# A change to a kernel

A Trainium2 kernel in raw Bass. Each change is traced through the code before it is run; then its result is given, and at the end why.

## The inputs

From the reference program:

~~~python
D_MODEL = 1024
BATCH = 1
SEQ = 1024
DEPTH = 1
CTX_LEN = 256
GRID_W = 64
N_MIXERS = 4
GROUP_WIDTH = D_MODEL // N_MIXERS
HEAD_DIM = 64
N_HEADS = GROUP_WIDTH // HEAD_DIM
CHUNK = 64
CONV_K = 3
GLA_GATE_RANK = 16
GLA_GATE_NORM = 16.0
RWKV_DECAY_RANK = 32
RWKV_A_RANK = 32
RWKV_G_RANK = 64
RWKV_GN_EPS = 64e-5
SSM_STATE = 128
SSM_GROUPS = 2
SSM_HPG = N_HEADS // SSM_GROUPS
SSM_XBC = GROUP_WIDTH + 2 * SSM_GROUPS * SSM_STATE
N_EXPERTS = 64
TOP_K = 8
EXPERT_DIM = 256
SHARED_DIM = 256
ROUTED_SCALE = 2.5
MOE_BLOCK = 128
RMS_EPS = 1e-6
IN_SPLITS = (
    GROUP_WIDTH, GROUP_WIDTH, GROUP_WIDTH, GROUP_WIDTH, GLA_GATE_RANK, GLA_GATE_RANK,
    GROUP_WIDTH, GROUP_WIDTH, GROUP_WIDTH, RWKV_DECAY_RANK, RWKV_DECAY_RANK, RWKV_A_RANK, RWKV_G_RANK,
    GROUP_WIDTH, SSM_XBC, N_HEADS, N_HEADS,
    3 * GROUP_WIDTH, GROUP_WIDTH, N_HEADS, N_HEADS, N_HEADS, N_HEADS,
)
IN_WIDTH = sum(IN_SPLITS)
kernel_name = "hymba_style_bidir_hybrid_moe_block"
~~~

The reference program's inputs, by name, type and shape:

~~~text
x: float32 [1, 1024, 1024]
c: float32 [1, 1024]
ctx: float32 [1, 256, 1024]
c_ctx: float32 [1024]
norm1_g: float32 [1, 1024]
norm2_g: float32 [1, 1024]
w_mod: float32 [1, 1024, 6144]
b_mod: float32 [1, 6144]
w_in: float32 [1, 1024, 4056]
w_out: float32 [1, 1024, 1024]
gla_gate_w2: float32 [1, 2, 16, 256]
gla_gate_b: float32 [1, 2, 256]
gla_norm_g: float32 [1, 256]
rwkv_w_w2: float32 [1, 2, 32, 256]
rwkv_w0: float32 [1, 2, 256]
rwkv_a_w2: float32 [1, 32, 256]
rwkv_a0: float32 [1, 256]
rwkv_g_w2: float32 [1, 64, 256]
rwkv_k_k: float32 [1, 256]
rwkv_k_a: float32 [1, 256]
rwkv_r_k: float32 [1, 4, 64]
rwkv_ln_g: float32 [1, 256]
rwkv_ln_b: float32 [1, 256]
ssm_conv_w: float32 [1, 3, 3, 768]
ssm_conv_b: float32 [1, 768]
ssm_A_log: float32 [1, 2, 4]
ssm_dt_bias: float32 [1, 2, 4]
ssm_D: float32 [1, 4]
ssm_norm_g: float32 [1, 256]
dn_conv_w: float32 [1, 3, 3, 768]
dn_A_log: float32 [1, 2, 4]
dn_dt_bias: float32 [1, 2, 4]
dn_norm_g: float32 [1, 256]
router_w: float32 [1, 1024, 64]
router_bias: float32 [1, 64]
exp_w_gate: float32 [1, 64, 1024, 256]
exp_w_up: float32 [1, 64, 1024, 256]
exp_w_down: float32 [1, 64, 256, 1024]
sh_w_gate: float32 [1, 1024, 256]
sh_w_up: float32 [1, 1024, 256]
sh_w_down: float32 [1, 256, 1024]
final_norm_g: float32 [1024]
~~~

## The kernel

This version passes the check below. Parts that the changes do not touch are left out, as marked.

~~~python
import concourse.bass as bass
from concourse import mybir
from contextlib import ExitStack
F32 = mybir.dt.float32
I32 = mybir.dt.int32
U32 = mybir.dt.uint32
ALU = mybir.AluOpType
ACT = mybir.ActivationFunctionType
AX = mybir.AxisListType
P = 128
D = 1024
KC = D // P
SEQ, CTX = 1024, 256
XT, CT = SEQ // P, CTX // P
# ... lines 15 to 22 left out
NE, TOPK, ED = 64, 8, 256
SUB = 4
BR = P // SUB
NSUB = (SEQ * TOPK + NE * (BR - 1)) // BR
NBLK = -(-NSUB // (2 * SUB)) * 2
NTAB = -(-NBLK * SUB // P)
RING = 3
DRING = 5
# ... lines 31 to 37 left out
        self.arena, self.at = arena, at
    def take(self, *shape):
        n = 1
        for s in shape:
            n *= s
        view = self.arena[:, self.at:self.at + n]
        self.at += n
        assert self.at <= self.arena.shape[1], ("SBUF is full", self.at)
        if len(shape) == 2:
            view = view.rearrange("p (a b) -> p a b", a=shape[0])
        elif len(shape) == 3:
            view = view.rearrange("p (a b c) -> p a b c", a=shape[0], b=shape[1])
        elif len(shape) == 4:
            view = view.rearrange("p (a b c d) -> p a b c d", a=shape[0], b=shape[1], c=shape[2])
        return view
def hold(eng, sem, value):
    eng.wait_ge(sem, value)
    if not isinstance(value, int):
        eng.nop(nofuse=True)
class Chain:
    def __init__(self, eng, sem):
        self.eng, self.sem, self.n, self.shift = eng, sem, 0, 0
# ... lines 60 to 141 left out
def front(nc, k, ctx, cr, x, ctx_in, c, c_ctx, w_mod, b_mod, norm1_g):
    sem = lambda n: ctx.semaphore(n)
# ... lines 144 to 151 left out
    W = cr.take(2, KC, D)
# ... lines 153 to 159 left out
    ps = k.ps
# ... lines 161 to 298 left out
def gla(nc, k, ctx, cr, w_in, gate_w2, gate_b, norm_g, ahead):
    sem = lambda n: ctx.semaphore("gla_" + n)
# ... lines 301 to 310 left out
    S, SM, tmp, tmp2 = cr.take(2, 2, 2 * HD), cr.take(2, 2, HD), cr.take(2, 2, HD), cr.take(2, 2, HD)
# ... lines 312 to 314 left out
    W = W0, cr.take(KC, 2 * GW)
    next_gain, next_dt, next_w = ahead
    pad, next_in = sem("next_dt_w_padded"), sem("next_weights_loaded")
# ... lines 318 to 333 left out
    score, update, masked, middle, state, result, result_out, vch = (sem("scores"), sem("updates"), sem("masked"),
                                                                     sem("middle_state"), sem("state"), sem("result"),
                                                                     sem("result_out"), sem("dve_chain"))
# ... lines 337 to 351 left out
        at = GW if (g == 0 and t < CT) else 0
        return g, t, slice(at, at + width), slice(g * 2 * GW + at, g * 2 * GW + at + width), width
    with nc.Block() as block:
        @block.sync
        def _(sp):
# ... lines 357 to 368 left out
            for n in range(2):
                at = C_XBC + 384 * n
                sp.dma_start(next_w[n], view[:, :, at:at + 384]).then_inc(next_in, 16)
            sp.dma_start(next_gain, norm_g[0:1, :].to_broadcast([P, GW])).then_inc(next_in, 16)
            sp.wait_ge(pad, 1)
            sp.dma_start(next_dt[:, :, 0:2 * NH], view[:, :, C_DT:C_DT + 2 * NH]).then_inc(next_in, 16)
            sp.wait_ge(next_in, 64)
# ... lines 376 to 384 left out
        def _(pe):
# ... lines 386 to 447 left out
            def turn(i, d):
                pe.wait_ge(scaled, 2 * i + d + 1)
                for n in range(4):
                    last = nc.tensor.transpose(pt[d][:, n * P:(n + 1) * P], QK[:, i % 2, d, n * P:(n + 1) * P],
                                               k.ident)
                last.then_inc(qk_turned, 1)
# ... lines 454 to 640 left out
class GatedPost:
# ... lines 642 to 644 left out
        self.O, self.G = left
# ... lines 646 to 656 left out
    def gate(self, act):
        self.nc.scalar.activation(self.G, self.G, ACT.Silu).then_inc(self.silu, 1)
    def part(self, w, h):
        return w.rearrange("p (q m) -> p m q", m=KC)[:, 4 * h:4 * h + 4, :]
    def turn(self, pe, bank):
        pe.wait_ge(self.mod.rows_out, 1)
        for m in range(4):
            last = self.nc.tensor.transpose(bank[:, m * P:(m + 1) * P], self.mod.R[:, m * P:(m + 1) * P], self.k.ident)
        last.then_inc(self.turned, 1)
    def rows(self, dve, chain):
# ... lines 667 to 676 left out
        nc.vector.tensor_tensor(Y, Y, self.G, ALU.mult).then_inc(self.ready, 1)
# ... lines 678 to 689 left out
def mamba(nc, k, ctx, cr, w_in, conv_w, conv_b, a_log, dt_bias, d_skip, norm_g, y_dram, c, w_mod, b_mod, norm2_g,
          left, high, own, spare, ahead):
    sem = lambda n: ctx.semaphore("ssm_" + n)
# ... lines 693 to 697 left out
    cr = Carve(cr.arena, high)
# ... lines 699 to 701 left out
    TAPS = 60
    WR, WC = cr.take(P), cr.take(TAPS)
# ... lines 704 to 725 left out
    with nc.Block() as block:
# ... lines 727 to 743 left out
        def _(pe):
# ... lines 745 to 750 left out
            def turn(t):
                if t == 0:
                    pe.wait_ge(csilu, 4)
                    pe.wait_ge(taps_out, 1)
                    pe.wait_ge(v_ready, 1)
                if t >= 4:
                    pe.wait_ge(t_out, t - 3)
                for m in range(4):
                    last = nc.tensor.transpose(k.ps[4 + t % 4][:, m * P:(m + 1) * P], C[:, m, t * P:(t + 1) * P], k.ident)
                last.then_inc(tr, 1)
            for p, (m, (a, w)) in enumerate(mains):
# ... lines 762 to 774 left out
                if m == 2 and mains[p + 1][0] == 3:
                    pe.wait_ge(done, p + 1)
                    pe.sem_inc(xb_used, 1)
# ... lines 778 to 795 left out
        def _(act):
# ... lines 797 to 810 left out
            def gated(pair):
                act.wait_ge(acc, pair + 1)
                lo = CTX if pair == 2 else 0
                for ct in (2 * pair, 2 * pair + 1):
                    nc.scalar.activation(C[:, ct, lo:], C[:, ct, lo:], ACT.Silu, bias=WC[:, 54 + ct:55 + ct]).then_inc(
# ... lines 816 to 836 left out
        def _(dve):
# ... lines 838 to 861 left out
            nc.vector.tensor_copy(WC, k.ps[6][:, 0:TAPS]).then_inc(taps_out, 1)
            dve.wait_ge(taps_out, 1)
            for pair in range(3):
# ... lines 865 to 867 left out
                convolved(nc, chain, U, C, WC, (2 * pair, 2 * pair + 1), 6, CTX if pair == 2 else 0).then_inc(acc, 1)
    cr = Carve(cr.arena, top)
# ... lines 870 to 875 left out
    S, tmp, tmp2 = cr.take(2, GW), cr.take(2, GW), cr.take(2, GW)
    next_gain, next_skip, next_ba, next_w = ahead
    next_pad, next_in = sem("next_ba_w_padded"), sem("next_weights_loaded")
# ... lines 879 to 888 left out
    with nc.Block() as block:
        @block.sync
        def _(sp):
            for n in range(2):
                at = D_QKV + 384 * n
                sp.dma_start(next_w[n], view[:, :, at:at + 384]).then_inc(next_in, 16)
            for n, s_ in enumerate((2, 5)):
                sp.dma_start(k.gate[n], b_mod[0:1, s_ * D:(s_ + 1) * D].to_broadcast([P, D])).then_inc(next_in, 16)
            sp.dma_start(next_gain, norm_g[0:1, :].to_broadcast([P, GW])).then_inc(next_in, 16)
            sp.dma_start(next_skip, d_skip[0:1, :].to_broadcast([P, NH])).then_inc(next_in, 16)
            sp.wait_ge(next_pad, 1)
            sp.dma_start(next_ba[:, :, 0:16], view[:, :, D_BA:D_BA + 16]).then_inc(next_in, 16)
            sp.wait_ge(next_in, 112)
# ... lines 902 to 1112 left out
class Solve:
# ... lines 1114 to 1196 left out
    def vector(self, dve, what, p):
        Y = self.Y[:, p % 2]
        flat = lambda b: b.rearrange("p x j -> p (x j)")
        turn = lambda dst, src: self.nc.vector.transpose(flat(dst), flat(src))
# ... lines 1201 to 1204 left out
        if what == "turn":
            turn(self.M, self.N0[:, p % 2]).then_inc(self.turned, 1)
            dve.wait_ge(self.turned, p + 1)
            self.nc.vector.tensor_tensor(Y, self.M, each(self.c.ident, 8), ALU.add).then_inc(self.begun, 1)
        elif what in ("square", "fourth"):
            if what == "square":
                dve.wait_ge(self.begun, p + 1)
            for n in range(2):
                self.act_done(dve, p, f"{what}{n}")
                turn(self.M[:, 4 * n:4 * n + 4], self.N[:, 4 * n:4 * n + 4]).then_inc(self.dve_s, 1)
# ... lines 1215 to 1222 left out
        elif what == "t32":
            self.dve_done(dve, p, "y8")
            turn(self.X, Y).then_inc(self.dve_s, 1)
        elif what == "y32":
            add("y32")
            self.dve_done(dve, p, "y32")
            turn(self.X, Y).then_inc(self.dve_s, 1)
# ... lines 1230 to 1234 left out
        last = nc.vector.tensor_scalar(C[:, ct, lo:], U[:, ct, lo:], WC[:, 4 * n_ct + ct:4 * n_ct + ct + 1], None, ALU.mult)
# ... lines 1236 to 1252 left out
NCH = 2 * NT
def deltanet(nc, k, ctx, cr, w_in, conv_w, a_log, dt_bias, y_dram, c, w_mod, left, high, own,
             spare, O, GZ, next_low):
    sem = lambda n: ctx.semaphore("dn_" + n)
# ... lines 1257 to 1260 left out
    BETA, G, TOT, LK, LQ = cr.take(NCH, 2, 2), cr.take(NCH, 2, 2), cr.take(NCH, 2, 2), cr.take(NCH, 2), cr.take(NCH, 2)
    A1, B, Q, CA, CQ, CK, GL = (cr.take(NCH, 2, 2) for _ in range(7))
    keep = cr.at
    cr = Carve(cr.arena, high[0])
# ... lines 1265 to 1268 left out
    cr = Carve(cr.arena, high[1])
    TAPS = 54
    WR, WC = cr.take(P), cr.take(TAPS)
# ... lines 1272 to 1275 left out
    mod = LateModulation(nc, k, sem, [spare.take(2, D) for _ in range(2)], cr, (2, 5), c, w_mod, 6)
# ... lines 1277 to 1294 left out
    with nc.Block() as block:
# ... lines 1296 to 1312 left out
        def _(pe):
# ... lines 1314 to 1349 left out
            for p, (m, (a, w)) in enumerate(mains):
# ... lines 1351 to 1358 left out
                if p + 1 < len(mains) and m == 2 and mains[p + 1][0] == 3:
                    pe.wait_ge(done, p + 1)
                    pe.sem_inc(qk_used, 1)
# ... lines 1362 to 1467 left out
        def _(dve):
# ... lines 1469 to 1504 left out
            nc.vector.tensor_copy(WC, k.ps[6][:, 0:TAPS]).then_inc(taps_out, 1)
# ... lines 1506 to 1513 left out
            for pair in range(2):
                dve.wait_ge(out, ends[pair])
                convolved(nc, chain, U, C, WC, (2 * pair, 2 * pair + 1), 6, CTX if pair == 0 else 0).then_inc(acc, 1)
# ... lines 1517 to 1530 left out
            convolved(nc, chain, U, C, WC, (4, 5), 6, 0).then_inc(acc, 1)
# ... lines 1532 to 1534 left out
    cr = Carve(cr.arena, keep)
    next_in = sem("next_weights_loaded")
# ... lines 1537 to 1540 left out
    S, t1, t2, RHS, UU, TQ = (cr.take(4, HD) for _ in range(6))
# ... lines 1542 to 1555 left out
    with nc.Block() as block:
        @block.sync
        def _(sp):
            for at, w, to in ((B_WL, 64, 0), (B_GL, 64, 64), (B_WL + 64, 32, 128)):
                sp.dma_start(next_low[:, :, to:to + w], view[:, :, at:at + w]).then_inc(next_in, 16)
            sp.wait_ge(next_in, 48)
# ... lines 1562 to 1729 left out
        def _(dve):
# ... lines 1731 to 1777 left out
            def result(p, u):
# ... lines 1779 to 1788 left out
                else:
                    dve.sem_inc(o_done, 1)
# ... lines 1791 to 1822 left out
class TurnedPost:
# ... lines 1824 to 1849 left out
    def turn(self, pe, n, bank):
        if n == 0:
            pe.wait_ge(self.ready, 1)
        else:
            pe.wait_ge(self.yr, n)
        q, h = n // 2, n % 2
        for c in range(8):
            for a in range(2):
                r = half(a)
                last = self.nc.tensor.matmul(bank[r, c * HD:(c + 1) * HD], self.O[r, h * 8 + c, q], self.k.ident[r, r],
                                             start=True, stop=True)
        last.then_inc(self.tr, 1)
# ... lines 1862 to 1868 left out
def rwkv(nc, k, ctx, cr, low, w_in, w_w2, w0, a_w2, a0, g_w2, k_k, k_a, r_k, ln_g, ln_b, yT_dram, w_out, WO, left,
         dn_norm_g, dn_yT_dram):
    sem = lambda n: ctx.semaphore("rwkv_" + n)
# ... lines 1872 to 1876 left out
    W = [Carve(cr.arena, cr.at - 4 * TOK).take(KC, 384)]
# ... lines 1878 to 2110 left out
    cr = Carve(cr.arena, top)
# ... lines 2112 to 2115 left out
    S, t1 = (lo.take(4, HD) for _ in range(2))
# ... lines 2117 to 2139 left out
    with nc.Block() as block:
# ... lines 2141 to 2303 left out
        def _(dve):
# ... lines 2305 to 2338 left out
            def result(p, u):
# ... lines 2340 to 2352 left out
                else:
                    dve.sem_inc(o_done, 1)
# ... lines 2355 to 2366 left out
    cr = Carve(cr.arena, free_later)
# ... lines 2368 to 2370 left out
    cr = Carve(cr.arena, top - 3 * 2 * TOK)
# ... lines 2372 to 2457 left out
def mixed_out(nc, k, ctx, cr, x, W, y_dram, yT_dram, xn_dram, X1, HT):
    sem = lambda n: ctx.semaphore("mix_" + n)
    y_in, x_in = [sem("y_even"), sem("y_odd")], [sem("x_even"), sem("x_odd")]
    yt, mm, xt = sem("y_turned"), sem("product_done"), sem("xn_turned")
    ya, yd, x1, sq, xn, ha, hd, st, vch = (sem("yT_by_act"), sem("yT_by_dve"), sem("x1_ready"), sem("squares"),
                                           sem("xn_ready"), sem("h_by_act"), sem("h_by_dve"), [sem("xn_even_stored"), sem("xn_odd_stored")],
                                           sem("chain"))
# ... lines 2465 to 2472 left out
    ps = k.ps
    result = lambda t, half: ps[(2 if t % 2 == 0 else 6) + half][:, :]
    with nc.Block() as block:
        @block.sync
        def _(sp):
# ... lines 2478 to 2481 left out
            for t in range(XT):
# ... lines 2483 to 2490 left out
                if t >= 1:
                    sp.wait_ge(xn, t)
                    sp.dma_start(xn_dram[(t - 1) * P:t * P, :], XN[:, (t - 1) % 2]).then_inc(st[(t - 1) % 2], 16)
            sp.wait_ge(xn, XT)
            sp.dma_start(xn_dram[(XT - 1) * P:XT * P, :], XN[:, (XT - 1) % 2]).then_inc(st[(XT - 1) % 2], 16)
# ... lines 2496 to 2498 left out
        def _(pe):
            def turn(t):
                pe.wait_ge(y_in[t % 2], 16 * (t // 2 + 1))
                if t >= 1:
                    pe.wait_ge(ya, t)
                    pe.wait_ge(yd, t)
                for c in range(KY):
                    last = nc.tensor.transpose(ps[c // 2][:, (c % 2) * P:(c % 2 + 1) * P],
                                               Y[:, t % 2, c * P:(c + 1) * P], k.ident)
                last.then_inc(yt, 1)
# ... lines 2509 to 2537 left out
        def _(act):
# ... lines 2539 to 2544 left out
            for t in range(XT + 1):
                if t + 1 < XT:
                    turned(t + 1)
                if t >= 1:
# ... lines 2549 to 2552 left out
                    nc.scalar.activation(junk[:, u % 2], X1[:, u], ACT.Square, accum_out=ss[:, u % 2]).then_inc(sq, 1)
# ... lines 2554 to 2560 left out
        def _(dve):
# ... lines 2562 to 2568 left out
            for t in range(XT + 1):
                if t + 1 < XT:
                    turned(t + 1)
                if t >= 1:
                    u = t - 1
                    dve.wait_ge(mm, u + 1)
                    for half in range(2):
                        c = slice(half * 512, (half + 1) * 512)
                        last = nc.vector.tensor_tensor(X1[:, u, c], result(u, half), k.gate[0][:, c], ALU.mult)
                    chain(last)
                    dve.wait_ge(x_in[u % 2], 16 * (u // 2 + 1))
                    nc.vector.tensor_tensor(X1[:, u], X1[:, u], X[:, u % 2], ALU.add).then_inc(x1, 1)
                    dve.wait_ge(sq, u + 1)
                    chain(nc.vector.tensor_scalar(rs[:, u % 2], ss[:, u % 2], 1.0 / D, RMS_EPS, ALU.mult, ALU.add))
                    rsqrt(nc, chain, rs[:, u % 2], ri[:, u % 2], rt)
                    if u >= 2:
                        dve.wait_ge(st[u % 2], 16 * (u // 2))
                        dve.wait_ge(xt, u - 1)
                    nc.vector.tensor_scalar(XN[:, u % 2], X1[:, u], ri[:, u % 2], None, ALU.mult).then_inc(xn, 1)
                    dve.wait_ge(xt, u + 1)
                    for c in range(KC // 2, KC):
                        last = nc.vector.tensor_scalar(HT[:, c, u * P:(u + 1) * P],
                                                       ps[5][:, (c - 4) * P:(c - 3) * P], k.mul_col[1][0][:, c:c + 1],
# ... lines 2592 to 2598 stand in the diff
                                 sem("hidden_ready"), sem("chain"))
    st = sem("base_stored")
# ... lines 2601 to 2606 stand in the diff
    SC, SB = cr.take(XT, NE), cr.take(XT, NE)
    RW, RB = cr.take(KC, NE), cr.take(NE)
    WG, WU = cr.take(KC, ED), cr.take(KC, ED)
# ... lines 2610 to 2612 left out
    M, W, RK, DS, R, SEL, RNK, TOT = (cr.take(XT, NE) for _ in range(8))
# ... lines 2614 to 2616 left out
    blk, nb_le, bx = cr.take(NTAB), cr.take(NTAB, NE), cr.take(3, NTAB)
    nb_4, step_4 = cr.take(NTAB, NE), cr.take(NE)
    TK, CI, BI = cr.take(XT).bitcast(I32), cr.take(P).bitcast(I32), cr.take(NTAB).bitcast(I32)
# ... lines 2620 to 2626 stand in the diff
    ps = k.ps
    with nc.Block() as block:
        @block.gpsimd
        def _(pool):
            nc.gpsimd.iota(TK, [[P, XT]], base=0, channel_multiplier=1).then_inc(tok, 1)
            nc.gpsimd.iota(BI, [[P, NTAB]], base=0, channel_multiplier=1).then_inc(tok, 1)
            nc.gpsimd.iota(CI, [[1, P]], base=0, channel_multiplier=0).then_inc(tok, 1)
            nc.gpsimd.memset(IDX, 0).then_inc(cleared, 1)
# ... lines 2635 to 2640 stand in the diff
            sp.dma_start(RB, router_b[0:1, :].to_broadcast([P, NE])).then_inc(b_in, 16)
            sp.dma_start(WG, kc(wg[0])).then_inc(gu_in, 16)
# ... lines 2643 to 2652 stand in the diff
            def gate_up(n, b, W):
                f, a = n // 2, (n % 2) * 512
                for c in range(KC):
                    last = nc.tensor.matmul(ps[b + 2 * (n % 2)][:, :], W[:, c, f::2], HT[:, c, a:a + 512],
                                            start=(c == 0), stop=(c == KC - 1))
                return last
# ... lines 2659 to 2671 left out
            gate_up(0, 1, WG)
            pe.wait_ge(m_ready, 1)
            nc.tensor.matmul(ps[5][:, :], k.gt, flat(M), start=True, stop=True)
            nc.tensor.matmul(ps[6][:, :], k.ones, flat(M), start=True, stop=True).then_inc(cum, 1)
            gate_up(0, 2, WU).then_inc(up, 1)
# ... lines 2677 to 2682 stand in the diff
            for n in range(3):
# ... lines 2684 to 2696 stand in the diff
                for t in range(lo, hi):
                    act.wait_ge(blocks_hot, t + 1)
                    nc.scalar.activation(OH_B[:, t % HOT], OH_B[:, t % HOT], ACT.Copy, scale=TOK_F[:, t:t + 1]).then_inc(
                        ids_hot, 1)
# ... lines 2701 to 2706 left out
            for n in range(4):
                act.wait_ge(up, n + 1)
                if n >= 2:
# ... lines 2710 to 2717 stand in the diff
            TT, TS, STT = nc.vector.tensor_tensor, nc.vector.tensor_scalar, nc.vector.scalar_tensor_tensor
            def gated(n):
                f, a = n // 2, (n % 2) * 512
# ... lines 2721 to 2725 left out
            def hot_rows(lo, hi):
                for t in range(lo, hi):
                    if t >= HOT:
                        dve.wait_ge(placed, t - HOT + 1)
                    TT(OH_B[:, t % HOT], each(COUNT[:, 0:NBLK], TOPK), over(BF[:, t], NBLK), ALU.is_equal).then_inc(
                        blocks_hot, 1)
                    TT(OH_R[:, t % HOT], each(COUNT, TOPK), over(RF[:, t], P), ALU.is_equal).then_inc(rows_hot, 1)
# ... lines 2733 to 2764 left out
            for s in range(TOPK):
# ... lines 2766 to 2776 left out
            nc.vector.tensor_copy(DST, DF)
            dve.wait_ge(ids, 2)
            gated(1)
            hot_rows(0, HOT)
            chain(TT(W, SC, M, ALU.mult))
            chain(nc.vector.tensor_reduce(den, W, AX.X, ALU.add))
# ... lines 2783 to 2791 stand in the diff
            chain(nc.vector.memset(step, 1.0))
            chain(nc.vector.memset(step[:, RING - 1::RING], 1.0 - RING))
            for g in range(NTAB):
# ... lines 2795 to 2798 left out
            chain(nc.vector.memset(step_4[:, DRING - 1::DRING], 1.0 - DRING))
# ... lines 2800 to 2803 left out
            chain(TS(up_to, END, 1.0 / SUB, 0.5 - 0.5 / SUB, ALU.mult, ALU.add))
            chain(TS(SEL[:, 0], END, 1.0 / SUB, 0.5 + 0.5 / SUB, ALU.mult, ALU.add))
            rounded(up_to)
            rounded(SEL[:, 0])
# ... lines 2808 to 2821 stand in the diff
        self.half = t + off // 2 if off // 2 else t
        self.q = off % 2
    @classmethod
    def at(cls, n):
        return cls(0, n)
def experts(nc, k, ctx, cr, wg, wu, wd, xn_dram, y_dram, TAB, END, IDX, base_dram, hid_dram, sh_down):
    sem = lambda n: ctx.semaphore("exp_" + n)
    two = lambda n: [sem(n + "_even"), sem(n + "_odd")]
    loaded = [sem(f"gate_up_in_slot{r}") for r in range(RING)]
    down_in = [sem(f"down_in_slot{r}") for r in range(DRING)]
    arrived, down_arrived = sem("gates_arrived"), sem("downs_arrived")
    idx, g_in, st = sem("index_ready"), two("rows_gathered"), two("y_stored")
# ... lines 2834 to 2837 left out
    lo_d, hi_d, lo_a, hi_a = (sem("low_chunks_by_dve"), sem("high_chunks_by_dve"), sem("low_chunks_by_act"),
                              sem("high_chunks_by_act"))
    dcopy = sem("downs_copied")
# ... lines 2841 to 2848 stand in the diff
    gates_of = lambda e: WGU[:, e % RING].rearrange("p g c n -> p (g c n)")
    downs_of = lambda e: WD[:, e % DRING].rearrange("p f n -> p (f n)")
    late_in = sem("combining_loaded")
    tiles = [downs_of(e)[:, h * D:(h + 1) * D] for e in (NE - 5, NE - 4, NE - 3) for h in range(2)]
    tiles += [gates_of(NE - 2)[:, h * D:(h + 1) * D] for h in range(2)]
    HS, WS = gates_of(NE - 3)[:, 0:2 * SEQ], gates_of(NE - 3)[:, 2 * SEQ:2 * SEQ + 2 * D]
    TRIPS = NBLK // 2 - 1
    LOW, HIGH = slice(0, KC // 2), slice(KC // 2, KC)
    def rows(u):
        at = (u + 1) % SUB * BR
        return slice(at, at + BR)
    def slot_of(eng, b, u):
        n = eng.value_load(TAB[0:1, bass.ds(b.n * SUB + u if u else b.n * SUB, 1)], min_val=0, max_val=RING - 1)
        return bass.ds(n, 1)
    def count_of(eng, b, u):
        return eng.value_load(TAB[0:1, bass.ds(b.n * SUB + (u + NTAB * P), 1)], min_val=1, max_val=NE)
    def down_slot_of(eng, b, u):
        n = eng.value_load(TAB[0:1, bass.ds(b.n * SUB + (u + 2 * NTAB * P), 1)], min_val=0, max_val=DRING - 1)
        return bass.ds(n, 1)
# ... lines 2868 to 2875 left out
    with nc.Block() as block:
        @block.sync
        def _(sp):
            def gate_up(e, r):
                for n, w in enumerate((wg, wu)):
                    sp.dma_start(WGU[:, r, n], w[0, e].rearrange("e (p c) n -> p (e c) n", c=KC)).then_inc(
                        loaded[r], 16)
            def down(e, r):
                sp.dma_start(WD[:, r], wd[0, e].rearrange("e (p c) n -> p (e c) n", c=2)).then_inc(down_in[r], 16)
            def released(e):
                copied = sp.value_load(END[0:1, bass.ds(e, 1)], min_val=1, max_val=NBLK)
                read = sp.value_load(END[0:1, bass.ds(e + NE, 1)], min_val=1, max_val=NBLK + 1)
                return copied, read
            def at(i, n):
                return i * ROUND + n if n else i * ROUND
            def follow(j, i):
                e, gates, downs = FROM + j, i * DRING, i * RING
                copied, read = released(at(i, e - RING))
# ... lines 2894 to 2896 left out
                gate_up(bass.ds(at(i, e), 1), e % RING)
                hold(sp, down_in[(e - 1) % DRING], downs * 16 + (16 * ((e - 1) // DRING) + 16))
                sp.sem_inc(down_arrived, 1)
                copied, read = released(at(i, e - DRING))
                hold(sp, dcopy, copied)
                hold(sp, dn, read)
                down(bass.ds(at(i, e), 1), e % DRING)
                hold(sp, loaded[e % RING], gates * 32 + (32 * (e // RING) + 32))
                sp.sem_inc(arrived, 1)
            ROUND, FROM = RING * DRING, DRING
# ... lines 2907 to 2913 stand in the diff
            for e in range(RING):
                sp.wait_ge(loaded[e], 32)
                sp.sem_inc(arrived, 1)
                if e < RING - 1:
                    sp.wait_ge(down_in[e], 16)
                    sp.sem_inc(down_arrived, 1)
            for e in range(RING, DRING):
                copied, read = released(e - RING)
# ... lines 2922 to 2924 left out
                gate_up(bass.ds(e, 1), e % RING)
                sp.wait_ge(down_in[e - 1], 16)
                sp.sem_inc(down_arrived, 1)
                sp.wait_ge(loaded[e % RING], 64)
                sp.sem_inc(arrived, 1)
# ... lines 2930 to 2934 left out
            sp.wait_ge(down_in[(NE - 1) % DRING], 16 * (1 + (NE - 1) // DRING))
            sp.sem_inc(down_arrived, 1)
            for n, e in enumerate((NE - 5, NE - 4, NE - 3)):
                copied, read = released(e)
                if n == 2:
# ... lines 2940 to 2942 left out
                    sp.dma_start(HS, hid_dram).then_inc(late_in, 16)
# ... lines 2944 to 2947 left out
                for t in (2 * n, 2 * n + 1):
                    sp.dma_start(tiles[t], base_dram[t * P:(t + 1) * P, :]).then_inc(late_in, 16)
# ... lines 2950 to 2953 left out
            for t in (XT - 2, XT - 1):
                sp.dma_start(tiles[t], base_dram[t * P:(t + 1) * P, :]).then_inc(late_in, 16)
            sp.wait_ge(late_in, 16 * (XT + 2))
        @block.gpsimd
        def _(pool):
            def gather(b):
                hold(pool, idx, b.n + 1)
                nc.gpsimd.indirect_dma_start(
                    out=G[:, b.q], out_offset=None, in_=xn_dram,
                    in_offset=bass.IndirectOffsetOnAxis(ap=ID[:, b.q], axis=0)).then_inc(g_in[b.q], 16)
            def copy_down(b, n=1):
                slots = [down_slot_of(pool, b, u) for u in range(SUB - 1)]
                hold(pool, down_arrived, count_of(pool, b, SUB - 2))
                if n:
                    hold(pool, dn, b.n + 1)
# ... lines 2969 to 2975 stand in the diff
            with pool.Fori(0, TRIPS - 2) as t:
                for off in range(2):
                    copy_down(Turn(t, off + 1))
                    gather(Turn(t, off + 5))
            for n in range(NBLK - 6, NBLK - 1):
                copy_down(Turn.at(n + 1))
                if n + 5 < NBLK:
                    gather(Turn.at(n + 5))
        @block.tensor
        def _(pe):
            def turn(b, n=1):
                hold(pe, g_in[b.q], b.half * 16 + 16)
                if n:
                    hold(pe, xa, b.n)
                    hold(pe, xd, b.n)
                for c in range(KC):
                    last = nc.tensor.transpose(ps[c // 4][:, (c % 4) * P:(c % 4 + 1) * P], G[:, b.q, c::KC], k.ident)
                last.then_inc(turned, 1)
            def hidden(b):
                slot = slot_of(pe, b, SUB - 1)
                hold(pe, arrived, count_of(pe, b, SUB - 1))
# ... lines 2997 to 3000 left out
                W = WGU[:, slot, :, :, :].rearrange("p a g c n -> p (a g) c n")
                out = lambda u: ps[2 + b.q][rows(u), :].rearrange("p (g n) -> p g n", g=2)
                def chunk(c):
                    first, end = c == 0, c == KC - 1
                    nc.tensor.matmul(out(SUB - 1), XTT[:, b.q, c, rows(SUB - 1)], W[:, :, c], start=first, stop=end)
                    for u in range(SUB - 1):
                        last = nc.tensor.matmul(out(u), XTT[:, b.q, c, rows(u)], WC[:, u, :, c], start=first, stop=end)
# ... lines 3008 to 3021 left out
            def widen(b):
                slot = down_slot_of(pe, b, SUB - 1)
                hold(pe, down_arrived, count_of(pe, b, SUB - 1))
# ... lines 3025 to 3028 left out
                W = WD[:, slot, :, :].rearrange("p a f n -> p (a f) n")
                for half in range(2):
                    for f in range(2):
                        c = slice(half * 512, (half + 1) * 512)
                        nc.tensor.matmul(ps[6 + half][rows(SUB - 1), :], HT[:, b.q, f, rows(SUB - 1)], W[:, f, c],
                                         start=(f == 0), stop=(f == 1))
                        for u in range(SUB - 1):
                            last = nc.tensor.matmul(ps[6 + half][rows(u), :], HT[:, b.q, f, rows(u)], WDC[:, u, f, c],
                                                    start=(f == 0), stop=(f == 1))
                last.then_inc(dn, 1)
            pe.sem_inc(up, 1)
            pe.sem_inc(dn, 1)
            pe.sem_inc(ya, 1)
            pe.sem_inc(yd, 1)
            def step(b0, b1, b3):
                hidden(b1)
                widen(b0)
                fold(b1)
                if b3 is not None:
                    turn(b3)
            turn(Turn.at(0), 0)
            turn(Turn.at(1))
            hidden(Turn.at(0))
            fold(Turn.at(0))
            turn(Turn.at(2))
            with pe.Fori(0, TRIPS - 1) as t:
                for off in range(2):
                    step(Turn(t, off), Turn(t, off + 1), Turn(t, off + 3))
            for n in range(NBLK - 4, NBLK - 1):
                step(Turn.at(n), Turn.at(n + 1), Turn.at(n + 3) if n + 3 < NBLK else None)
            widen(Turn.at(NBLK - 1))
        @block.scalar
        def _(act):
            def flat_half(b):
                hold(act, turned, b.n + 1)
                for c in range(KC // 2):
                    last = nc.scalar.activation(XTT[:, b.q, c], ps[0][:, c * P:(c + 1) * P], ACT.Identity,
                                                bias=k.add_col[1][0][:, c:c + 1], scale=k.mul_col[1][0][:, c:c + 1])
                last.then_inc(xa, 1)
            def silu(b):
                hold(act, up, b.n + 2)
                nc.scalar.activation(SG[:, b.q], ps[2 + b.q][:, 0:ED], ACT.Silu).then_inc(sil, 1)
            def store(b):
                hold(act, dn, b.n + 2)
                hold(act, st[b.q], b.half * 16 + 16)
                nc.scalar.copy(YB[:, b.q, 0:512], ps[6][:, :]).then_inc(ya, 1)
                hold(act, ya, b.n + 2)
                hold(act, yd, b.n + 2)
                act.dma_start(y_dram[bass.ds(b.n * P, P), :], YB[:, b.q]).then_inc(st[b.q], 16)
# ... lines 3078 to 3115 left out
            act.wait_ge(st[0], 16 * (TRIPS + 2))
            act.wait_ge(st[1], 16 * (TRIPS + 2))
        @block.vector
        def _(dve):
# ... lines 3120 to 3126 left out
            def index(b):
                nc.vector.tensor_copy(ID[:, b.q], IDX[:, bass.ds(b.n, 1)]).then_inc(idx, 1)
            def gated(b):
                hold(dve, sil, b.n + 1)
                nc.vector.tensor_tensor(H[:, b.q], SG[:, b.q], ps[2 + b.q][:, ED:], ALU.mult).then_inc(hid, 1)
            def store(b):
                hold(dve, dn, b.n + 2)
                hold(dve, st[b.q], b.half * 16 + 16)
                nc.vector.tensor_copy(YB[:, b.q, 512:], ps[7][:, :]).then_inc(yd, 1)
# ... lines 3136 to 3148 left out
            def step(b0, b1, b2, b3, b5):
# ... lines 3150 to 3153 left out
                    high(b2, slots)
                store(b0)
                if b3 is not None:
                    flat_half(b3)
                if b5 is not None:
                    index(b5)
            index(Turn.at(0))
            index(Turn.at(1))
            high(Turn.at(0), low(Turn.at(0), 0), 0)
            flat_half(Turn.at(0))
            index(Turn.at(2))
            flat_half(Turn.at(1))
            index(Turn.at(3))
            slots = low(Turn.at(1))
# ... lines 3168 to 3170 left out
            index(Turn.at(4))
# ... lines 3172 to 3174 left out
            for n in range(NBLK - 4, NBLK - 1):
                step(*(Turn.at(n + d) if n + d < NBLK else None for d in (0, 1, 2, 3, 5)))
            store(Turn.at(NBLK - 1))
    return others, gates_of(NE - 1), tiles, HS, WS
def combine(nc, k, ctx, late, arena, DST, WK, y_dram, final_g, out):
    others, slot, X1, HS, WS = late
    cr = Carve(arena, others)
    sem = lambda n: ctx.semaphore("fin_" + n)
    NB = 2 * TOPK
    BY_DVE = 4
    BY_PE = TOPK - BY_DVE
    g_in, gain_in = [sem(f"rows_{n}") for n in range(NB)], sem("gain")
# ... lines 3187 to 3189 left out
    mix, sq, ready, st = sem("mixed"), sem("squares"), sem("ready"), [sem("even_stored"), sem("odd_stored")]
    G = cr.take(NB, D)
# ... lines 3192 to 3199 left out
    ps = k.ps
    with nc.Block() as block:
        @block.gpsimd
        def _(pool):
            for n in range(XT * TOPK):
# ... lines 3205 to 3211 left out
                nc.gpsimd.indirect_dma_start(
                    out=G[:, n % NB], out_offset=None, in_=y_dram,
                    in_offset=bass.IndirectOffsetOnAxis(ap=DST[:, t, s:s + 1], axis=0)).then_inc(g_in[n % NB], 16)
        @block.sync
        def _(sp):
            sp.dma_start(FG, final_g.rearrange("(a n) -> a n", a=1).to_broadcast([P, D])).then_inc(gain_in, 16)
            for t in range(XT):
                sp.wait_ge(ready, t + 1)
                sp.dma_start(out[0, t * P:(t + 1) * P, :], OUT[:, t % 2]).then_inc(st[t % 2], 16)
# ... lines 3221 to 3223 left out
        def _(pe):
            for t in range(XT):
# ... lines 3226 to 3232 left out
                for i in range(BY_PE):
                    n = t * TOPK + BY_DVE + i
                    pe.wait_ge(g_in[n % NB], 16 * (n // NB + 1))
# ... lines 3236 to 3241 left out
        def _(act):
# ... lines 3243 to 3249 left out
            def first_row(t):
                n = t * TOPK
                act.wait_ge(g_in[n % NB], 16 * (n // NB + 1))
                if t >= 2:
                    act.wait_ge(mix, t - 1)
                nc.scalar.activation(ACC[:, t % 2], G[:, n % NB], ACT.Identity, scale=WK[:, t, 0:1]).then_inc(first, 1)
# ... lines 3256 to 3258 left out
            for t in range(XT):
# ... lines 3260 to 3266 left out
                nc.scalar.activation(junk[:, t % 2], X1[t], ACT.Square, accum_out=ss[:, t:t + 1]).then_inc(sq, 1)
        @block.vector
        def _(dve):
            chain = Chain(dve, vch)
            def weighted(t):
                A = ACC[:, t % 2]
                dve.wait_ge(first, t + 1)
                for s in range(1, BY_DVE):
                    n, w = t * TOPK + s, WK[:, t, s:s + 1]
                    dve.wait_ge(g_in[n % NB], 16 * (n // NB + 1))
                    if s > 1:
                        dve.wait_ge(used, t * (BY_DVE - 1) + s - 1)
                    nc.vector.scalar_tensor_tensor(A, G[:, n % NB], w, A, ALU.mult, ALU.add).then_inc(used, 1)
                dve.wait_ge(used, (t + 1) * (BY_DVE - 1))
            def mixed(t):
# ... lines 3282 to 3289 left out
                nc.vector.tensor_tensor(X1[t], X1[t], A, ALU.add).then_inc(mix, 1)
            def normed(lo, hi):
# ... lines 3292 to 3295 left out
                for t in range(lo, hi):
                    if t >= 2:
                        dve.wait_ge(st[t % 2], 16 * (t // 2))
# ... lines 3299 to 3309 left out
def block_kernel(nc, io, out):
    ctx = ExitStack()
    with ctx:
        k = Kernel()
        arena = ctx.enter_context(nc.sbuf_tensor("arena", [P, 52800], F32))
        k.ps = [ctx.enter_context(nc.psum_tensor(f"bank{n}", [P, 512], F32)) for n in range(8)]
        k.ps = [b[:, :] for b in k.ps]
        y_dram = nc.dram_tensor("mixed", (SEQ, 2 * GW), F32, kind="Internal").ap()
        yT_dram = nc.dram_tensor("mixed_turned", (2 * GW, SEQ), F32, kind="Internal").ap()
        cr = Carve(arena, 0)
# ... lines 3320 to 3330 left out
        at = lambda a: Carve(arena, a)
# ... lines 3332 to 3340 left out
        with Phase(nc) as c:
            left = mamba(nc, k, c, at(free), io["w_in"], io["ssm_conv_w"], io["ssm_conv_b"], io["ssm_A_log"],
                         io["ssm_dt_bias"], io["ssm_D"], io["ssm_norm_g"], y_dram, io["c"], io["w_mod"], io["b_mod"],
                         io["norm2_g"], left, 34960, for_mamba, at(25664), for_deltanet)
        with Phase(nc) as c:
            deltanet(nc, k, c, at(free), io["w_in"], io["dn_conv_w"], io["dn_A_log"], io["dn_dt_bias"],
                     y_dram, io["c"], io["w_mod"], left, (34528, 49904), for_deltanet, at(23616),
                     *dn_left, at(47395).take(KC, 160))
        WO = at(44000).take(KC, D)
        with Phase(nc) as c:
            rwkv(nc, k, c, at(free), keep, io["w_in"], io["rwkv_w_w2"], io["rwkv_w0"], io["rwkv_a_w2"], io["rwkv_a0"],
                 io["rwkv_g_w2"], io["rwkv_k_k"], io["rwkv_k_a"], io["rwkv_r_k"], io["rwkv_ln_g"], io["rwkv_ln_b"],
                 yT_dram[0:GW], io["w_out"], WO, dn_left, io["dn_norm_g"], yT_dram[GW:])
        small = Carve(arena, keep)
        DST, WK = small.take(XT, TOPK).bitcast(I32), small.take(XT, TOPK)
        TAB, IDX = small.take(3 * NTAB * P).bitcast(I32), small.take(P).bitcast(I32)
        LAST = small.take(2 * NE).bitcast(I32)
        rest = small.at
        X1, HT = small.take(XT, D), small.take(KC, SEQ)
        xn_dram = nc.dram_tensor("normed_rows", (SEQ, D), F32, kind="Internal").ap()
        hid_dram = nc.dram_tensor("shared_hidden", (P, 2 * SEQ), F32, kind="Internal").ap()
        base_dram = nc.dram_tensor("rows_before_experts", (SEQ, D), F32, kind="Internal").ap()
        yb_dram = nc.dram_tensor("expert_rows", (NBLK * P, D), F32, kind="Internal").ap()
        with Phase(nc) as c:
# ... lines 3365 to 3371 stand in the diff
        with Phase(nc) as c:
            combine(nc, k, c, late, arena, DST, WK, yb_dram, io["final_norm_g"], out)
_INS = ['x', 'c', 'ctx', 'c_ctx', 'norm1_g', 'norm2_g', 'w_mod', 'b_mod', 'w_in', 'w_out',
# ... lines 3375 to 3377 left out
        'router_bias', 'exp_w_gate', 'exp_w_up', 'exp_w_down', 'sh_w_gate', 'sh_w_up', 'sh_w_down', 'final_norm_g']
def kernel(**inputs):
# ... lines 3380 to 3389 left out
    out = nc.dram_tensor("out_0_dram", (1, SEQ, D), _mybir.dt.float32, kind="ExternalOutput").ap()
# ... lines 3391 to 3393 left out
~~~

## The check

Each version is built for the chip and then run in the instruction-level simulator with its race detector on. The run must end, and the outputs must be finite and agree with the reference within bounds. A version can fail by a data race, a semaphore race, a deadlock, NaN or inf, wrong values, a read of memory that it has not written, or a refusal by the build. The simulator fills memory that was never written with NaN and refuses most reads of bytes that still belong to an earlier tile.

## Change 1, to the kernel above

~~~diff
--- before.py
+++ after.py
@@ -2592,7 +2592,7 @@
                                                        k.add_col[1][0][:, c:c + 1], ALU.mult, ALU.add)
                     last.then_inc(hd, 1)
 def shared_and_route(nc, k, ctx, cr, HT, router_w, router_b, wg, wu, X1, base_dram, hid_dram, DST, WK, TAB, LAST,
-                     IDX):
+                     IDX, xn_dram, exp_wg, exp_wu, ahead):
     sem = lambda n: ctx.semaphore("route_" + n)
     r_in, b_in, gu_in = sem("router_loaded"), sem("bias_loaded"), sem("gate_up_loaded")
     lg, sc, up, sil, hid, vch = (sem("logits_ready"), sem("scores_ready"), sem("up_done"), sem("silu_done"),
@@ -2601,6 +2601,8 @@
     m_ready, cum, tok, ids, bex_t, bex_r, half_lg, turned_in = (
         sem("mask_ready"), sem("ranks_ready"), sem("counts_made"), sem("ids_made"), sem("block_ends_counted"),
         sem("block_experts_turned"), sem("logits_by_expert"), sem("logits_out"))
+    next_rows, next_w = ahead
+    next_in, rows_in, idx_out = sem("expert_weights_loaded"), sem("first_rows_gathered"), sem("ids_out")
     id2, places, rows_hot, blocks_hot, ids_hot, placed, cleared = (
         sem("stacked_identity"), sem("places_ready"), sem("rows_hot"), sem("blocks_hot"), sem("ids_hot"),
         sem("tile_placed"), sem("table_cleared"))
@@ -2620,7 +2622,7 @@
     TOK_F, COUNT, ID2 = cr.take(XT), cr.take(P), cr.take(NE)
     LT = cr.take(2, 512)
     BF, RF = cr.take(XT, TOPK), cr.take(XT, TOPK)
-    HOT = 4
+    HOT = 6
     OH_R, OH_B = cr.take(HOT, TOPK, P), cr.take(HOT, TOPK, NBLK)
     flat = lambda b: b.rearrange("p t e -> p (t e)")
     kc = lambda w: w.rearrange("(p c) n -> p c n", c=KC)
@@ -2635,6 +2637,12 @@
             pool.wait_ge(tok, 3)
             nc.gpsimd.tensor_copy(TOK_F, TK).then_inc(ids, 1)
             nc.gpsimd.tensor_copy(COUNT, CI).then_inc(ids, 1)
+            pool.wait_ge(idx_out, 1)
+            for n in range(2):
+                nc.gpsimd.indirect_dma_start(
+                    out=next_rows[:, n], out_offset=None, in_=xn_dram,
+                    in_offset=bass.IndirectOffsetOnAxis(ap=IDX[:, n:n + 1], axis=0)).then_inc(rows_in, 16)
+            pool.wait_ge(rows_in, 32)
         @block.sync
         def _(sp):
             sp.dma_start(RW, kc(router_w[0])).then_inc(r_in, 16)
@@ -2643,10 +2651,14 @@
             sp.dma_start(WU, kc(wu[0])).then_inc(gu_in, 16)
             for t in range(XT):
                 sp.dma_start(base_dram[t * P:(t + 1) * P, :], X1[:, t]).then_inc(st, 16)
+            sp.wait_ge(st, 16 * XT)
+            for e in range(2):
+                for n, w in enumerate((exp_wg, exp_wu)):
+                    sp.dma_start(next_w[:, e, n], w[0, e].rearrange("(p c) n -> p c n", c=KC)).then_inc(next_in, 16)
             for f in range(2):
                 sp.wait_ge(hid, 2 * f + 2)
                 sp.dma_start(hid_dram[:, f * SEQ:(f + 1) * SEQ], HID[:, f]).then_inc(hid_st, 16)
-            sp.wait_ge(st, 16 * XT)
+            sp.wait_ge(next_in, 64)
             sp.wait_ge(hid_st, 32)
         @block.tensor
         def _(pe):
@@ -2677,6 +2689,14 @@
             for n in range(1, 4):
                 if n >= 2:
                     pe.wait_ge(hid, n - 1)
+                if n == 3:
+                    for t in range(XT):
+                        pe.wait_ge(rows_hot, t + 1)
+                        pe.wait_ge(ids_hot, t + 1)
+                        for s in range(TOPK):
+                            last = nc.tensor.matmul(ps[0][:, 0:NBLK], OH_R[:, t % HOT, s], OH_B[:, t % HOT, s],
+                                                    start=(t == 0 and s == 0), stop=(t == XT - 1 and s == TOPK - 1))
+                        last.then_inc(placed, 1)
                 gate_up(n, 1, WG)
                 gate_up(n, 2, WU).then_inc(up, 1)
             pe.wait_ge(bex_t, 1)
@@ -2684,13 +2704,6 @@
                 for g in range(NTAB):
                     last = nc.tensor.transpose(ps[7 - n][0:1, g * P:(g + 1) * P], bx[:, n, g:g + 1], k.ident)
             last.then_inc(bex_r, 1)
-            for t in range(XT):
-                pe.wait_ge(rows_hot, t + 1)
-                pe.wait_ge(ids_hot, t + 1)
-                for s in range(TOPK):
-                    last = nc.tensor.matmul(ps[0][:, 0:NBLK], OH_R[:, t % HOT, s], OH_B[:, t % HOT, s],
-                                            start=(t == 0 and s == 0), stop=(t == XT - 1 and s == TOPK - 1))
-                last.then_inc(placed, 1)
         @block.scalar
         def _(act):
             def hot_ids(lo, hi):
@@ -2710,8 +2723,7 @@
                     act.wait_ge(hid, n - 1)
                 nc.scalar.activation(SG[:, n % 2], ps[1 + 2 * (n % 2)][:, :], ACT.Silu).then_inc(sil, 1)
                 if n == 1:
-                    hot_ids(0, HOT)
-            hot_ids(HOT, XT)
+                    hot_ids(0, XT)
         @block.vector
         def _(dve):
             chain = Chain(dve, vch)
@@ -2783,9 +2795,14 @@
             chain(nc.vector.reciprocal(den, den))
             chain(TS(den, den, 2.5, None, ALU.mult))
             chain(TT(W, W, over(den, NE), ALU.mult))
+            hot_rows(HOT, XT)
             for s in range(TOPK):
                 chain(STT(SEL, R, float(s + 1), W, ALU.is_equal, ALU.mult))
                 chain(nc.vector.tensor_reduce(WK[:, :, s], SEL, AX.X, ALU.add))
+                if s == 5:
+                    dve.wait_ge(cleared, 1)
+                    dve.wait_ge(placed, XT)
+                    nc.vector.tensor_copy(IDX[:, 0:NBLK], ps[0][:, 0:NBLK]).then_inc(idx_out, 1)
             gated(2)
             dve.wait_ge(tok, 2)
             chain(nc.vector.tensor_copy(blk, BI))
@@ -2808,14 +2825,11 @@
             nc.vector.tensor_copy(LAST[0:1, 0:NE], up_to[0:1, :])
             nc.vector.tensor_copy(LAST[0:1, NE:], SEL[0:1, 0])
             gated(3)
-            hot_rows(HOT, XT)
             dve.wait_ge(bex_r, 1)
             nc.vector.tensor_copy(TAB[0:1, 0:NTAB * P], ps[7][0:1, 0:NTAB * P])
             nc.vector.tensor_copy(TAB[0:1, NTAB * P:2 * NTAB * P], ps[6][0:1, 0:NTAB * P])
             chain(nc.vector.tensor_copy(TAB[0:1, 2 * NTAB * P:], ps[5][0:1, 0:NTAB * P]))
-            dve.wait_ge(cleared, 1)
-            dve.wait_ge(placed, XT)
-            chain(nc.vector.tensor_copy(IDX[:, 0:NBLK], ps[0][:, 0:NBLK]))
+            dve.wait_ge(idx_out, 1)
 class Turn:
     def __init__(self, t, off):
         self.n = t * 2 + off if off else t * 2
@@ -2841,8 +2855,8 @@
     WGU, WD = cr.take(RING, 2, KC, ED), cr.take(DRING, 2, D)
     others = cr.at
     masks = Carve(cr.arena, P)
-    G, XTT, YB = cr.take(2, D), cr.take(2, KC, P), masks.take(2, D)
-    WC, WDC = cr.take(SUB - 1, 2, KC, ED), cr.take(SUB - 1, 2, D)
+    XTT, YB = cr.take(2, KC, P), masks.take(2, D)
+    WC, WDC, G = cr.take(SUB - 1, 2, KC, ED), cr.take(SUB - 1, 2, D), cr.take(2, D)
     HT, SG, H = masks.take(2, 2, P), masks.take(2, ED), masks.take(2, ED)
     ID = cr.take(2, 1).bitcast(I32)
     ps = k.ps
@@ -2907,7 +2921,10 @@
             sp.sem_inc(st[0], 16)
             sp.sem_inc(st[1], 16)
             for e in range(RING):
-                gate_up(bass.ds(e, 1), e)
+                if e < 2:
+                    sp.sem_inc(loaded[e], 32)
+                else:
+                    gate_up(bass.ds(e, 1), e)
                 down(bass.ds(e, 1), e)
             for e in range(RING, DRING):
                 down(bass.ds(e, 1), e)
@@ -2969,7 +2986,9 @@
                 for u in range(SUB - 1):
                     last = nc.gpsimd.tensor_copy(down_copy(u), down_of(slots[u]))
                 last.then_inc(dcopy, 1)
-            for n in range(4):
+            for n in range(2):
+                pool.sem_inc(g_in[n], 16)
+            for n in range(2, 4):
                 gather(Turn.at(n))
             copy_down(Turn.at(0), 0)
             gather(Turn.at(4))
@@ -3365,7 +3384,10 @@
             mixed_out(nc, k, c, at(small.at), io["x"], WO, y_dram, yT_dram, xn_dram, X1, HT)
         with Phase(nc) as c:
             shared_and_route(nc, k, c, at(small.at), HT, io["router_w"], io["router_bias"], io["sh_w_gate"],
-                             io["sh_w_up"], X1, base_dram, hid_dram, DST, WK, TAB, LAST, IDX)
+                             io["sh_w_up"], X1, base_dram, hid_dram, DST, WK, TAB, LAST, IDX, xn_dram,
+                             io["exp_w_gate"], io["exp_w_up"],
+                             (at(rest + RING * 4 * D + DRING * 2 * D + 2 * D + (SUB - 1) * 6 * D).take(2, D),
+                              at(rest).take(2, 2, KC, ED)))
         with Phase(nc) as c:
             late = experts(nc, k, c, at(rest), io["exp_w_gate"], io["exp_w_up"], io["exp_w_down"], xn_dram, yb_dram, TAB, LAST, IDX,
                            base_dram, hid_dram, io["sh_w_down"])
~~~

### Trace

**Step 1. The hunks in order.**
- `shared_and_route` gains `xn_dram, exp_wg, exp_wu, ahead`.
- New semaphores `next_in`, `rows_in`, `idx_out`; new views `next_rows`, `next_w`.
- `HOT` goes from 4 to 6, so `OH_R` and `OH_B` grow.
- Pool waits `idx_out` and gathers two blocks into `next_rows`.
- SP waits `st` earlier, then loads four weight tensors into `next_w`.
- PE moves the placement matmuls (`ps[0]`) to before `gate_up(3)`.
- ACT runs `hot_ids(0, XT)` after Silu 1.
- DVE moves `hot_rows(HOT, XT)` forward and copies `IDX` inside the `WK` loop; its tail waits `idx_out`.
- `experts` carves `G` after `WDC`; SP and Pool replace two loads and two gathers by `sem_inc`.
- The call site passes two carved views.

**Step 2. Addresses of the carried buffers.** With D = 1024, `WGU` is 3·2·8·256 = 12D, `WD` 10D, `XTT` 2D, `WC` 12D and `WDC` 6D. `G` therefore starts 42D after the carve's start. The call site computes 12D + 10D + 2D + 18D = 42D, the same place, with the same shape (2, D). `next_w` is `take(2, 2, KC, ED)` at `rest`, which is slots 0 and 1 of `WGU[:, r, n]`. The experts' total is unchanged, since `G` only moved, and `others` is taken before it.

**Step 3. Does `next_w` overwrite live data?** It holds 2·2·8·256 = 8192 floats, exactly `X1` (8·1024). `HT`, which `gate_up` still reads, starts at `rest` + 8192, outside it. The printed reader of `X1` in this phase is the `base_dram` store; `sp.wait_ge(st, 16 * XT)` now stands before the loads, so all eight stores have signalled in full. That wait closes the WAR.

**Step 4. Does `next_rows` overlap the route phase's carve?** The carve starts at `rest` + 16D, so it may use 26D = 26624 floats. The one-hot buffers now take 6·8·128 + 6·8·80 = 9984. Other printed takes: `SC`/`SB` 1024, `RW`/`RB` 576, `WG`/`WU` 4096, eight of 512 = 4096, tables 460, integer tiles 139, `TOK_F`/`COUNT`/`ID2` 200, `LT` 1024, `BF`/`RF` 128. That makes 21727. `HID` (2·1024) and `SG` (2·512) are implied by their use, giving 24799. About 1825 floats remain for the small tiles in left-out lines. The total cannot be formed, but nothing printed reaches 42D.

**Step 5. Weight layout.** `gate_up` in `experts` uses `"e (p c) n -> p (e c) n"` with one expert; the new load uses `"(p c) n -> p c n"` with the same `c=KC`. Both put row p·8 + c at chunk c. Four DMAs of 16 give 64, and only the full 64 is waited on.

**Step 6. Can the new PE order deadlock?** NBLK = 80 and XT = 8. PE finishes `gate_up` for n = 2, then at n = 3 waits `hid` ≥ 2. `gated(1)` stands before `hot_rows(0, HOT)` on DVE, so `hid` 2 does not depend on placement. DVE makes tiles 0 to 5, then tile 6 waits `placed` ≥ 1 and tile 7 `placed` ≥ 2. ACT, having done Silu 1, scales tile t at `blocks_hot` ≥ t + 1. PE places tile 0 at `rows_hot` 1 and `ids_hot` 1, releasing tile 6; tile 1 releases tile 7. `placed` reaches 8. DVE's wait at s = 5 follows `hot_rows(HOT, XT)`, so it is satisfiable.
Silu 2 comes after all eight tiles; `up` 3 was signalled before placement and `gated(2)` follows the `IDX` copy. Then `gate_up(3)` gives `up` 4, Silu 3 and `gated(3)`. PE waits `bex_t` only after `gate_up(3)`. No cycle appears.

**Step 7. One-hot slots.** Tile 6 reuses slot 0. `placed` ≥ 1 follows PE's matmuls of tile 0, which followed `ids_hot` ≥ 1, so both the read and ACT's in-place write are finished. `BF`, `RF` and `COUNT` were already needed by the first `hot_rows`; the moved call reads nothing newer.

**Step 8. Bank 0.** Is `ps[0]` shared? `gate_up` uses 1 to 4, the ranks 5 and 6, the turned tables 5 to 7. Any use among the left-out logits lines feeds the routing that `rows_hot` depends on. One group opens with `start` at t = 0, s = 0, and nothing interleaves in the bank. DVE reads it after `placed` 8 while PE works in banks 3 and 4.

**Step 9. `IDX`.** Pool's memset is ordered by `cleared`; the copy increments `idx_out`, and Pool waits on it before using `IDX[:, n:n + 1]`, a [P, 1] offset of the kind `combine` also uses. The removed chain had ordered the tail; `dve.wait_ge(idx_out, 1)` now does. `xn_dram` was stored in the preceding phase; its final wait lies in left-out lines, and the old gathers came later only by a phase. Pool waits `rows_in` 32 before leaving.

**Step 10. Semaphores in `experts`.** `loaded[0]` and `loaded[1]` get 32 from SP, matching two DMAs; the next load into slot 0 is issued only after SP's own `wait_ge(loaded[e], 32)`. `g_in[0]` gets 16 from Pool. Could gather 2's increments help meet `turn(0)`'s wait for 16? Gather 2 holds `idx` ≥ 3, and `index(Turn.at(2))` follows `flat_half(Turn.at(0))`, which holds `turned` ≥ 1, hence after `turn(0)`. The Trainium skill advises a DMA semaphore be 0 at first use; `st` is already primed by `sp.sem_inc(st[0], 16)` before its DMAs in the passing kernel, so this priming has a precedent, though there not on a Pool queue.

**Step 11. `G` and `ID` reuse.** Gather 2 overwrites `G[:, 0]` after `turned` 1; gather 3 needs `index(3)`, after `flat_half(1)`, so after `turned` 2. The removed gathers 0 and 1 also tied `index(0)` to later DVE work. Now `ID[:, 0]` is written by `index(0)` and again by `index(2)` with no reader between. Both are on VectorE, a strict FIFO queue, with several operations and waits between; the skill page says the next op does not normally start until the pipe empties, with exceptions for visibility to reads. Gather 2 waits for the third increment, so the surviving value is the later one. A detector that demands a completion wait for this pair is a small residual doubt.

**Step 12. Weighing.** Addresses, counts and order agree. The riskiest new access is the load of `next_w` over `X1`, closed by the moved `sp.wait_ge(st, 16 * XT)`. Remaining doubts are the hidden small tiles below 42D and the unread `ID` writes; neither shows a fault. The forecast is a pass.

Verdict before the run: it passes the check (chance of passing: 80 in 100).

### Result

The version failed with a data race.

~~~text
RaceCondition: Single-core race (core 0)
WRITE(arena) without proper synchronization with prior op WRITE(arena) which is DVE instruction #1588, but this WRITE is only synchronized with DVE instructions through #1587.
Prior Instruction I-20578 : DVE TensorCopy out=[dt.int32@arena_set+51776:[[52800, 128], [1, 1]]] in=[dt.int32@arena_set+6464:[[52800, 128], [1, 1]]]  update:S[exp_index_ready]++1
Current Instruction I-20646 : DVE TensorCopy out=[dt.int32@arena_set+51776:[[52800, 128], [1, 1]]] in=[dt.int32@arena_set+6466:[[52800, 128], [1, 1]]]  update:S[exp_index_ready]++1
~~~

## Trying a fix

Step 11 found this. I-20578 is `index(Turn.at(0))` (#1588, source column +6464), and I-20646 is `index(Turn.at(2))` (+6466). Both write `ID[:, 0]` at +51776, ordered only through #1587. With gathers 0 and 1 removed, both early copies are dead; `ID[:, 1]` repeats the slip. `idx` needs only their counts.

~~~diff
--- before.py
+++ after.py
@@ -3177,6 +3177,5 @@
                 if b5 is not None:
                     index(b5)
-            index(Turn.at(0))
-            index(Turn.at(1))
+            dve.sem_inc(idx, 2)
             high(Turn.at(0), low(Turn.at(0), 0), 0)
             flat_half(Turn.at(0))
~~~

`index(Turn.at(2))` becomes the first writer of `ID[:, 0]` in the phase, and `index(Turn.at(3))` of `ID[:, 1]`, so no unordered earlier write remains. `idx` still reaches 3 and 4 for gathers 2 and 3, and later counts are unchanged. No space moves. The risk is a second fault later in `experts`, perhaps around the primed `g_in` or `loaded`, that this one hid; their orders held when recounted. Chance of passing: 86 in 100.

The patched version stopped with an error in the simulator.

~~~text
RuntimeError: Attempt to update semaphore #111 exp_rows_gathered_even in software dma but it must start at 0 and instead its value is 16
~~~

### A second try, on top of the first

The first fault is gone: the index race is not reported, and another fault that it hid now shows. Semaphore #111, `exp_rows_gathered_even`, is `g_in[0]`. Pool's new loop `pool.sem_inc(g_in[n], 16)` raises it to 16, and gather 2, now its first gather, is a software DMA whose semaphore must start at 0. `g_in[1]` has the same slip before gather 3. Step 10's precedent, `st`, belongs to DMAs that ACT issues, and `loaded` to those of SP, so neither covers Pool. A repair must start both semaphores at 0; the one tried here lowers every wait by the missing 16. The only printed waiter is `turn` on PE: blocks 0 and 1 need no wait, since `pool.wait_ge(rows_in, 32)` closed their gathers a phase earlier, and later blocks need `b.half * 16`.

~~~diff
--- before.py
+++ after.py
@@ -2987,6 +2987,4 @@
                     last = nc.gpsimd.tensor_copy(down_copy(u), down_of(slots[u]))
                 last.then_inc(dcopy, 1)
-            for n in range(2):
-                pool.sem_inc(g_in[n], 16)
             for n in range(2, 4):
                 gather(Turn.at(n))
@@ -3004,5 +3002,6 @@
         def _(pe):
             def turn(b, n=1):
-                hold(pe, g_in[b.q], b.half * 16 + 16)
+                if not isinstance(b.half, int) or b.half:
+                    hold(pe, g_in[b.q], b.half * 16)
                 if n:
                     hold(pe, xa, b.n)
~~~

Gathers 2 and 3 find `g_in` at 0 and raise it to 16, which `turn` awaits for blocks 2 and 3; each later pair adds 16 as `b.half` adds one. Gather 2 still follows `turn(0)` through `turned`, `flat_half` and `idx`. No space changes. A waiter on `g_in` in a left-out line would hang, and wrong carried data could still show; both seem unlikely. Chance of passing: 86 in 100.

The patched version passed the check.

The pass confirms that, with 0 and 1 fetched a phase earlier, no other fault of the check remains; the patched version was not run on a chip. It cures both faults, keeps the early gathers and loads, and drops only dead copies, priming and the waits of blocks 0 and 1 on `g_in`. The second try's "follows `turn(0)` through `turned`, `flat_half` and `idx`" rests on a left-out DVE body. The mends of `ID[:, 1]` and `g_in[1]` were not tested alone. The first try's "`ID[:, 1]` repeats the slip" is not shown, and the message names only `ID[:, 0]`. `turn(Turn.at(1))` holds `xd` ≥ 1. If, as seems likely, the left-out DVE `flat_half` increments `xd` and waits on `turned`, then `index(Turn.at(3))` follows the completion of `flat_half(Turn.at(0))`, which stands after `index(Turn.at(1))`, and that pair was ordered.

## Why change 1 failed

The rule that decides the race comes from the message: program order on DVE alone does not order two writes to the same bytes.

Before the change, DVE learned that the first write had finished by a round trip. `gather` held `idx` ≥ 1 and incremented `g_in[0]`; `turn` held that and incremented `turned`. DVE's `flat_half`, whose body is left out, likely waits on `turned`, as ACT's does.

The second rule is also the simulator's: a semaphore that a software DMA updates must be at 0 when that DMA first uses it. The passing kernel kept it, since only gathers raised `g_in` on its printed lines.

For the race, likely only the checker objects. The Trainium skill's VectorE page measures stale same-engine reads between consecutive operations, cured by one intervening operation. Here several DVE operations intervene, and nobody reads the first value. That exact write pair was not run on a chip.

The trace in hindsight. Step 11 named the exact pair and noted that the removed gathers had tied `index(0)` to later DVE work. It then let "a strict FIFO queue, with several operations and waits between" outweigh this, leaving a "small residual doubt". The assumption was that queue order counts as completion order for two writes. Step 12 carried it on: its "neither shows a fault" is false of the `ID` writes, and so is its "order agree". It also called the load over `X1` the riskiest access and left the priming of `g_in` out of its remaining doubts.

The printed code gave a hint: DVE waits on its own increments, as in `dve.wait_ge(taps_out, 1)` directly after its own copy, though there the wait guards later reads and not a second write. Following `idx` from `index(0)` would have shown that its first remaining printed waiter is gather 2, which needs the third increment, made by the racing write itself.

Step 10 held the second fault. It softened the rule of a start at 0 to something that the skill "advises", and took `st` as a precedent while noting that this was "not on a Pool queue". The second run showed that this difference decides. Its statement that `index(Turn.at(2))` follows `turn(0)` because `flat_half` holds `turned` rests on a line printed for ACT only; the pass of the patched version speaks for it.

To carry over. When a change removes the consumer of a semaphore, check whether that consumer's wait was also the path by which the producing engine learned that its own earlier write had finished before it rewrites the same slot. In this checker, order on the DVE queue does not replace that wait. When the change replaces a software DMA's increment, lower the waits instead of priming the semaphore: it must be at 0 when a software DMA first uses it.
